# A change to a kernel

A Trainium2 kernel in raw Bass. Each change is traced through the code before it is run; then its result is given, and at the end why.

## The inputs

From the reference program:

~~~python
D_MODEL = 2048
BATCH = 1
SEQ = 256
DEPTH = 1
MEM_LEN = 256
MEM_HEADS = 4
MEM_HEAD_DIM = D_MODEL // MEM_HEADS
SC_W = D_MODEL // 4
SC_K = 3
RW_HEAD_DIM = 64
RW_W = D_MODEL // 4
RW_HEADS = RW_W // RW_HEAD_DIM
RW_LORA_W = 96
RW_LORA_A = 96
RW_LORA_G = 256
RW_DECAY_SCALE = math.exp(-0.5)
RW_LN_EPS = 64e-5
RET_HEADS = 4
RET_DK = 128
RET_DV = 2 * RET_DK
RET_CHUNK = 128
RET_LN_EPS = 1e-5
NSA_HEADS = 8
NSA_KV_HEADS = 2
NSA_DH = 64
NSA_GROUP = NSA_HEADS // NSA_KV_HEADS
CMP_LEN = 32
CMP_STRIDE = 16
CMP_HIDDEN = 256
SEL_BLOCK = 64
SEL_TOP = 16
WINDOW = 512
Q_BLOCK = 128
FFN_DIM = 5632
FFN_K = 3
ROPE_THETA = 10000.0
EPS = 1e-6
N_BRANCH = 4
SC_SIZES = (SC_W, SC_W, SC_W)
RW_SIZES = (RW_W, RW_W, RW_W, RW_LORA_W, RW_LORA_A, RW_LORA_G)
RET_SIZES = (RET_HEADS * RET_DK, RET_HEADS * RET_DK, RET_HEADS * RET_DV, RET_HEADS * RET_DV)
NSA_SIZES = (NSA_HEADS * NSA_DH,) + (NSA_KV_HEADS * NSA_DH,) * 6 + (NSA_HEADS * 3,)
GATE_SIZES = (D_MODEL,) * N_BRANCH
~~~

The reference program's inputs, by name, type and shape:

~~~text
x: float32 [1, 256, 2048]
mem: float32 [1, 256, 2048]
positions: int32 [1, 256]
ln_mix_pre: float32 [1, 2048]
ln_mix_post: float32 [1, 2048]
ln_mem_q: float32 [1, 2048]
ln_mem_kv: float32 [1, 2048]
ln_mem_post: float32 [1, 2048]
ln_ffn_pre: float32 [1, 2048]
ln_ffn_post: float32 [1, 2048]
w_in: float32 [1, 2048, 16088]
sc_conv: float32 [1, 3, 512]
rw_mu: float32 [1, 1984]
rw_w0: float32 [1, 512]
rw_w2: float32 [1, 96, 512]
rw_a0: float32 [1, 512]
rw_a2: float32 [1, 96, 512]
rw_g2: float32 [1, 256, 512]
rw_k_k: float32 [1, 512]
rw_k_a: float32 [1, 512]
rw_r_k: float32 [1, 8, 64]
rw_lnx_g: float32 [1, 512]
rw_lnx_b: float32 [1, 512]
nsa_cmp_pos: float32 [1, 2, 32, 64]
nsa_cmp_w1: float32 [1, 2, 2048, 256]
nsa_cmp_w2: float32 [1, 2, 256, 64]
w_branch: float32 [1, 2560, 2048]
w_out: float32 [1, 2048, 2048]
mem_wq: float32 [1, 2048, 2048]
mem_wkv: float32 [1, 2048, 4096]
mem_wo: float32 [1, 2048, 2048]
ffn_w_up: float32 [1, 2048, 11264]
ffn_conv_w: float32 [1, 3, 11264]
ffn_conv_b: float32 [1, 11264]
ffn_w_down: float32 [1, 5632, 2048]
~~~

## The kernel

This version passes the check below. Parts that the changes do not touch are left out, as marked.

~~~python
import math
from contextlib import ExitStack
import numpy as np
import concourse.bass as bass
from concourse import mybir
D = 2048
T = 256
P = 128
KT = D // P
MEM_HEADS, MEM_DH = 4, 512
RW_TILES, RW_CH = 4, 64
NCH = T // RW_CH
# ... lines 13 to 23 left out
def constant_columns():
# ... lines 25 to 36 left out
    cols["rot64"] = rot
# ... lines 38 to 80 left out
NVEC = sum(c for _, c in VEC)
# ... lines 82 to 99 left out
SCALED = [("shift", 0), ("shift", 1), ("shift", 2), ("shift", 3), ("shift", 4), ("sc", 0), ("sc", 1), ("sc", 2), ("sc", 3),
          ("kv", 0), ("kv", 1), ("q", 0), ("rq", 0), ("rk", 0), ("rg", 0), ("rg", 1)]
SCALED = {key: n + 1 for n, key in enumerate(SCALED)}
# ... lines 103 to 120 left out
def program(nc, A, const_dram, decay_dram, const_at, out):
    f32, i32 = mybir.dt.float32, mybir.dt.int32
    ALU, ACT, AX = mybir.AluOpType, mybir.ActivationFunctionType, mybir.AxisListType
    MUL, ADD, SUB, MAX, MIN = ALU.mult, ALU.add, ALU.subtract, ALU.max, ALU.min
    ctx = ExitStack()
    with ctx:
# ... lines 127 to 129 left out
        def sem(name):
            if name not in sems:
                sems[name] = ctx.enter_context(nc.semaphore(name))
            return sems[name]
        NC = const_dram.shape[1]
        cst = sb("cst", [P, NC])
        vec = sb("vec", [P, NVEC])
# ... lines 137 to 151 left out
        trig = part(20480, 2, 2, T)
# ... lines 153 to 155 left out
        def cc(name):
            a, n = const_at[name]
            return cst[:, a:a + n]
        def vv(name, i=0, n=1, rows=P):
            a, _ = VEC_AT[name]
            return vec[0:rows, a + i:a + i + n]
# ... lines 162 to 166 left out
        sm = ctx.enter_context(nc.psum_tensor("sm", [P, 6, 512], f32))
# ... lines 168 to 182 left out
        qn = slab(23056, 1024, T)
# ... lines 184 to 253 left out
        def bc(ap, n):
            return ap.unsqueeze(1).to_broadcast([ap.shape[0], n, ap.shape[1]])
# ... lines 256 to 263 left out
        def _(sp):
            def load_x(q):
                sp.dma_start(xT[:, 4 * q:4 * q + 4, :], A["xT"][:, 4 * q:4 * q + 4, :]).then_inc(sem(f"x_loaded{q}"), 16)
# ... lines 267 to 279 left out
            load_half(0, 0, A["w_rw"][MIX[0][1]])
            load_half(1, 0, A["w_rw"][MIX[1][1]])
            load_x(1)
            load_x(2)
            load_half(0, 1, A["w_rw"][MIX[0][1]])
            load_half(1, 1, A["w_rw"][MIX[1][1]])
# ... lines 286 to 290 left out
            for n, (what, i) in enumerate(MIX):
# ... lines 292 to 297 left out
                if n >= 2:
                    load(n, A[src][j], one)
                if n == 6:
                    sp.dma_start(posi[:, :], A["positions"].to_broadcast([P, T])).then_inc(sem("pos_loaded"), 16)
                    sp.dma_start(lora[0:96, 0:2, :], A["lora_wa"]).then_inc(sem("lora_loaded"), 16)
                    sp.dma_start(lora[:, 2:4, :], A["lora_g"]).then_inc(sem("lora_loaded"), 16)
                    sp.dma_start(arena[:, 27152:27536], A["w_cmp2"]).then_inc(sem("lora_loaded"), 16)
            for j in range(KT):
                load(M_WOUT + j, A["w_out"][j], one)
                if j == 1:
                    sp.wait_ge(sem("half_used"), 2 * (M_WOUT - 3) + 2)
                    sp.dma_start(memn, A["memT"]).then_inc(sem("mem_loaded"), 16)
                if j == 3:
                    sp.wait_ge(sem("half_used"), 2 * (M_WOUT - 3) + 2)
                    sp.dma_start(res, A["xT"]).then_inc(sem("x_loaded0"), 16)
            for j in range(KT):
                load(M_MK + j, A["w_mk"][j], one)
            for base, name, count in ((M_MV, "w_mv", 4), (M_WQ, "w_q", 4), (M_WO, "w_o", 4), (M_UP, "w_up", 22),
                                      (M_DOWN, "w_dn", 2)):
                loop(base, count, 4, [(lambda i, j=j: A[name][i * 4 + j]) for j in range(4)])
            for j in range(8, 11 * QUADS):
                if j == 12:
                    sp.wait_ge(sem("res_turned"), 16)
                    sp.dma_start(post, A["post"].to_broadcast([P, D])).then_inc(sem("post_loaded"), 16)
                load(M_DOWN + j, A["w_dn"][j], one)
# ... lines 323 to 327 left out
        def _(pe):
# ... lines 329 to 385 left out
            def merged_turned(g):
                pe.wait_ge(sem("merged"), g + 1)
                for k in range(4):
                    for s in range(2):
                        c = k % 2 * T + s * P
                        mm = pe.transpose(sm[:, 4 + k // 2, c:c + P], merged[:, s, (4 * g + k) * P:(4 * g + k + 1) * P],
                                          cc("ident"))
# ... lines 393 to 406 left out
            def compressed_sums():
                for kv in range(2):
                    pe.wait_ge(outd, AT["cmp", 0] + 3 + kv)
                    for t in range(2):
                        for l in range(2):
                            mm = pe.matmul(sm[:, 5, 256 + 60 * kv + 30 * t:286 + 60 * kv + 30 * t],
                                           hidY[kv][:, 256 * l + P * t:256 * l + P * t + P], cc("add30"),
# ... lines 414 to 457 left out
            def go(n, h=0):
                while at_half[0] < 2 * n + h:
                    mix_half(*divmod(at_half[0], 2))
                    at_half[0] += 1
            def sumsq(src, need, first, done, tiles=KT):
                for k in range(tiles):
                    if k % 4 == 0:
                        pe.wait_ge(sem(need), first + k // 4)
                    mm = pe.matmul(sm[:, 5, 0:T], cc("ones128"), src[:, k, :], start=k == 0, stop=k == tiles - 1)
                mm.then_inc(sem(done), 1)
            def per_head(fn):
                for g in range(16):
                    for h in range(2):
                        mm = fn(slice(64 * h, 64 * h + 64), (g + 8 * h) % 16)
# ... lines 472 to 481 left out
            def rw_lora():
# ... lines 483 to 485 left out
                for s in range(2):
                    mm = pe.matmul(sm[:, 5, 256 + s * 24:256 + s * 24 + 24], gsig[96:120, s * P:(s + 1) * P],
                                   cc("ident")[96:120, 96:120], start=True, stop=True)
# ... lines 489 to 504 left out
            def rw_kk():
                pe.wait_ge(sem("rw_kk_sq"), 1)
                for j in range(2):
                    mm = pe.matmul(sm[:, 2 + j, :], cc("ones64"), tmp[:, j * 512:(j + 1) * 512], start=True, stop=True)
                mm.then_inc(sem("rw_kk_mm"), 1)
            def rw_bonus():
                pe.wait_ge(sem("rw_g_out"), 1)
                pe.wait_ge(sem("rw_ready"), 1)
                for j in range(2):
                    mm = pe.matmul(sm[:, j, :], cc("ones64"), Zr[:, j * 512:(j + 1) * 512], start=True, stop=True)
# ... lines 515 to 545 left out
            def four(base, off, fn):
                rows = [slice(64 * h, 64 * h + 64) for h in range(2)]
# ... lines 548 to 579 left out
            def rw_mean():
                pe.wait_ge(sem("rw_y_out"), NCH)
                for j in range(2):
                    mm = pe.matmul(sm[:, j, :], cc("ones64"), Yc[:, j * 512:(j + 1) * 512], start=True, stop=True)
                mm.then_inc(sem("rw_norm_mm"), 1)
            def rw_var():
                pe.wait_ge(sem("rw_ysq"), 1)
                for j in range(2):
                    mm = pe.matmul(sm[:, 2 + j, :], cc("ones64"), Xm[:, j * 512:(j + 1) * 512], start=True, stop=True)
                mm.then_inc(sem("rw_norm_mm"), 1)
            def nsa_dup():
                pe.wait_ge(sem("scaled"), SCALED["kv", 0])
                for kv in range(2):
                    for g in range(2):
                        mm = pe.matmul(sm[:, 4 + kv, g * T:(g + 1) * T], cc(f"dup{g}"), kvr[:, kv, :],
                                       start=True, stop=True)
                mm.then_inc(sem("nsa_dup_mm"), 1)
            def nsa_rot_k():
                pe.wait_ge(sem("scaled"), SCALED["kv", 1])
                pe.wait_ge(sem("nsa_blk"), 2)
                pe.matmul(sm[:, 4, 0:T], cc("rot64"), kvr[:, 2, :], start=True, stop=True)
                mm = pe.matmul(sm[:, 4, T:2 * T], cc("rot64"), kvr[:, 4, :], start=True, stop=True)
                mm.then_inc(sem("nsa_rope_mm"), 1)
            def nsa_dup_k():
                pe.wait_ge(sem("nsa_ready"), 1)
                for b in range(2):
                    for g in range(2):
                        mm = pe.matmul(sm[:, 4 + b, g * T:(g + 1) * T], cc(f"dup{g}"), kvr[:, 2 + 2 * b, :],
                                       start=True, stop=True)
                mm.then_inc(sem("nsa_dupk_mm"), 1)
            def nsa_vtok():
                pe.wait_ge(sem("nsa_kx"), 1)
                for b in range(2):
                    for s in range(2):
                        mm = pe.transpose(sm[:, 4, (2 * b + s) * P:(2 * b + s + 1) * P],
                                          kvr[:, 3 + 2 * b, s * P:(s + 1) * P], cc("ident"))
                mm.then_inc(sem("nsa_vtok_mm"), 1)
            def nsa_cmp_out():
                pe.wait_ge(sem("nsa_hid"), 1)
                pe.wait_ge(sem("nsa_hidV"), 1)
                pe.wait_ge(sem("nsa_vtok"), 1)
                for k in range(2):
                    mm = pe.matmul(sm[:, 4, 0:30], cw2k[:, k, :], hidK[:, k, :], start=k == 0, stop=k == 1)
                mm.then_inc(sem("nsa_cmp_mm"), 1)
                for g in range(2):
                    for k in range(2):
                        mm = pe.matmul(sm[0:64, 5, g * 64:g * 64 + 64],
                                       hidV[:, k, g].rearrange("p h c -> p (h c)"), cw2v[:, k, :],
                                       start=k == 0, stop=k == 1)
                mm.then_inc(sem("nsa_cmp_mm"), 1)
# ... lines 630 to 643 stand in the diff
                        mm = pe.matmul(sm[:, 4, (2 * q + s) * 30:(2 * q + s + 1) * 30], qn[:, q, s * P:(s + 1) * P],
                                       kcx[:, q // 2].rearrange("p h c -> p (h c)"), start=True, stop=True)
                mm.then_inc(sem("nsa_cmps_mm"), 1)
            def nsa_cmp_T():
                pe.wait_ge(sem("nsa_cmp_arg"), 2)
                for q in range(4):
                    for s in range(2):
                        u = 4 * q + 2 * s
                        mm = pe.transpose(sm[0:64, 4 + q // 2, (q % 2) * T + s * P:(q % 2) * T + s * P + P],
                                          pcs[:, u:u + 2].rearrange("p h c -> p (h c)"), cc("ident"))
                mm.then_inc(sem("nsa_cmpT_mm"), 1)
            def unit_scores(u):
                q, b = divmod(u, 2)
                if u:
                    pe.wait_ge(sem("nsa_p"), u)
                else:
                    pe.wait_ge(sem("rw_yc"), 2)
                k = kx[:, b, q // 2]
                pe.matmul(sm[:, 0, 0:256], qn[:, q, 0:P], k[:, :, 0:P], start=True, stop=True)
                pe.matmul(sm[:, 1, :], qn[:, q, P:T], k, start=True, stop=True).then_inc(sem("nsa_s_mm"), 1)
            def unit_T(u):
                pe.wait_ge(sem("nsa_p_scaled"), u + 1)
                if u:
                    pe.wait_ge(sem("nsa_pT"), u)
                for h in range(2):
                    pe.transpose(sm[:, 2, h * T:h * T + P], pu[:, h * P:(h + 1) * P], cc("ident"))
                    pe.transpose(sm[:, 2, h * T + P:h * T + T], pu[:, 256 + h * T:256 + h * T + P], cc("ident"))
                    mm = pe.transpose(sm[:, 3, h * P:(h + 1) * P], pu[:, 256 + h * T + P:256 + h * T + T], cc("ident"))
                mm.then_inc(sem("nsa_T_mm"), 1)
            def unit_pv(u):
                q, b = divmod(u, 2)
                g = q // 2
                if b == 0:
                    if q == 0:
                        pe.wait_ge(sem("nsa_pcT"), 1)
                    if q >= 2:
                        pe.wait_ge(sem("nsa_o"), q - 1)
                pe.wait_ge(sem("nsa_pT"), u + 1)
                for h in range(2):
                    r = slice(64 * h, 64 * h + 64)
# ... lines 684 to 709 left out
            def ret_sum(src, need, val, name):
                pe.wait_ge(sem(need), val)
                for h in range(4):
                    mm = pe.matmul(sm[:, 4 + h // 2, h % 2 * T:h % 2 * T + T], cc("ones128"), src[:, 2 * h, :],
# ... lines 714 to 732 left out
            for t in range(2):
                mm = pe.matmul(sm[:, 5, t * P:t * P + 64], rstd[:, t * P:(t + 1) * P], cc("ident")[:, 0:64],
# ... lines 735 to 767 left out
            go(32)
            rw_level(5)
            go(32, 1)
            rw_level2(5)
            go(33, 1)
            rw_chunk_a(0)
            go(34)
            rw_chunk_b(0)
            go(34, 1)
            rw_chunk_c(0)
            nsa_rot_k()
            go(35)
            rw_chunk_a(1)
            go(35, 1)
            rw_chunk_b(1)
            nsa_dup_k()
            go(36)
            rw_chunk_c(1)
            go(36, 1)
            rw_chunk_a(2)
            nsa_vtok()
            go(37)
            rw_chunk_b(2)
            go(37, 1)
            rw_chunk_c(2)
            go(38)
            rw_chunk_a(3)
            go(38, 1)
            rw_chunk_b(3)
            compressed_sums()
            go(39)
            rw_chunk_c(3)
            go(39, 1)
            nsa_cmp_out()
            go(40)
            rw_mean()
            go(40, 1)
# ... lines 805 to 812 stand in the diff
                go(46 + 3 * u // 2, u % 2)
                if u:
                    unit_pv(u - 1)
                unit_scores(u)
                if u == 0:
                    go(46, 1)
                    nsa_cmp_T()
                go(47 + 3 * u // 2, u % 2)
                unit_T(u)
            go(58)
            unit_pv(7)
            go(61, 1)
            ret_scores()
            go(63)
            ret_out()
            go(66)
            ret_sum(osq, "rv_mean", 1, "ret_mm")
            for g in range(1, GROUPS):
                go(M_GATES + GROUP_CHUNKS * g + 3)
                merged_turned(g - 1)
            go(NMIX)
            prod_out = sem("prod_out")
            one = lambda k, v: v
            def high_products(m, h, at, x, k0, n, dst, start, stop=False):
                pe.wait_ge(sem("hi_done"), at(2, 2 * m + h + 1))
                w = wsplit[(2 * m + h) % 4]
                for k in range(n):
                    mm = pe.matmul(dst, w[:, 0, k, :], x[:, k0 + k, :], start=start and k == 0,
                                   stop=stop and k == n - 1, skip_group_check=True)
                return mm
            def low_products(m, h, at, x, k0, n, dst, stop):
                pe.wait_ge(lo_done, at(2, 2 * m + h + 1))
                w = wsplit[(2 * m + h) % 4]
                for k in range(n):
                    mm = pe.matmul(dst[:, T:2 * T], w[:, 1, k, :], x[:, k0 + k, 0:T], start=False,
                                   stop=stop and k == n - 1, skip_group_check=True)
                return mm
# ... lines 850 to 891 left out
            def y_norm(value):
                pe.wait_ge(sem("y_acc"), value)
                pe.matmul(sm[:, 5, 0:T], cc("ones128"), acc, start=True, stop=True).then_inc(sem("norm_mm"), 1)
# ... lines 895 to 940 left out
            def turned(h):
                pe.wait_ge(sem("ma_pn"), h + 1)
                for m in range(2):
                    for s in range(2):
                        mm = pe.transpose(sm[:, 2, m * T + s * P:m * T + (s + 1) * P], pm[:, s, m * P:(m + 1) * P],
                                          cc("ident"))
# ... lines 947 to 973 left out
            pe.matmul(sm[:, 5, 0:T], cc("ones128"), acc, start=True, stop=False)
            pe.wait_ge(sem("last_sq"), 1)
            pe.matmul(sm[:, 5, 0:T], cc("ones128"), sq[:, 1, :], start=False, stop=True).then_inc(sem("norm_mm"), 1)
# ... lines 977 to 986 left out
            for q in range(4):
# ... lines 988 to 1001 left out
                for k in range(4 * q, 4 * q + 4):
                    mm = pe.matmul(sm[:, 5, 0:T], cc("ones128"), msq[:, k, :], start=k == 0, stop=k == 15)
# ... lines 1004 to 1014 left out
                    pe.wait_ge(sem("g_split"), k0 + 2)
                if c == 0 and h == 0:
                    n = 1 if s == FIRST else 2
                    if quad == 0:
                        pe.wait_ge(prod_out, R_DOWN - 2 + n)
                    else:
                        pe.wait_ge(sem("y_out"), 2 * (quad - 1) + n)
                pe.wait_ge(lo_done, 2 * m + h + 1)
                for j in range(2):
                    x = g[:, k + j, s * P:(s + 1) * P]
                    pe.matmul(bank[:, s, :], x, w[:, 0, j, :], start=k0 + j == 0, stop=False, skip_group_check=True)
                    pe.matmul(bank[:, s, :], x, w[:, 1, j, :], start=False, stop=False, skip_group_check=True)
                    mm = pe.matmul(bank[:, s, :], g[:, k + j, T + s * P:T + (s + 1) * P], w[:, 0, j, :], start=False,
                                   stop=k0 + j == FT - 1, skip_group_check=True)
                if s != FIRST:
                    mm.then_inc(half_used, 1)
                elif c == 10 and h == 1:
                    mm.then_inc(sem("y_mm"), 1)
            for quad in range(QUADS):
                for c in range(11):
                    if quad == QUADS - 1 and c >= 9:
                        continue
                    order = [(0, FIRST), (0, 1 - FIRST), (1, FIRST), (1, 1 - FIRST)]
                    if c in (0, 10):
                        order = [(0, FIRST), (1, FIRST), (0, 1 - FIRST), (1, 1 - FIRST)]
                    for h, s in order:
                        down_half(quad, c, h, s)
                    if quad == 0 and c == 0:
                        for s in range(2):
                            mm = pe.matmul(sm[:, 5, s * P:s * P + 64], root5[:, s * P:(s + 1) * P], cc("ident")[:, 0:64],
                                           start=True, stop=True)
                        mm.then_inc(sem("res_T_mm"), 1)
            for s in (FIRST, 1 - FIRST):
                for c in (9, 10):
                    for h in range(2):
                        down_half(QUADS - 1, c, h, s)
        @block.scalar
# ... lines 1052 to 1058 stand in the diff
                act.activation(rstd[:, :], sm[:, 5, 0:T], ACT.Sqrt, bias=small[:, 391:392], scale=1.0 / D) \
                   .then_inc(sem("norm_std"), 1)
            act.wait_ge(sem("eps_set"), 1)
            act.activation(small[:, 392:393], small[:, 391:392], ACT.Sqrt)
            act.wait_ge(sem("gains_loaded"), 16)
            half_loaded, half_used = [sem(f"half_loaded{i}") for i in range(4)], sem("half_used")
            one = lambda k, v: v
            def high(m, h, at, n=8):
                act.wait_ge(half_loaded[2 * (m % 2) + h], at(8, 16 * (m // 2 + 1)))
                if m >= 2:
                    act.wait_ge(half_used, at(2, 2 * m + h - 3))
                act.activation(wsplit[(2 * m + h) % 4][:, 0, 0:n, :], raw[:, m % 2, h, 0:n, :], cp)                    .then_inc(sem("hi_done"), 1)
            def x_high(q):
                act.wait_ge(sem(f"x_loaded{q}"), 16)
                for k in range(4 * q, 4 * q + 4):
                    act.activation(H[:, k, 0:T], xT[:, k, :], cp, scale=vv("ln_mix_pre", k)).then_inc(sem("hsplit_high"), 1)
# ... lines 1075 to 1090 stand in the diff
                if what in ("rv", "br", "cmp") or what == "gate" and i % 4 < 3:
                    return
                act.wait_ge(half_used, 2 * n + 2)
                if what == "gate":
                    g, unit = i // 16, i // 4 % 4
                    if g == 0 and unit == 3:
                        act.wait_ge(sem("obr_split"), 1)
                    elif unit == 0:
                        act.wait_ge(sem("merged"), g)
                    for s in range(2):
                        z = bank[:, s, :] if unit == 0 else sm[:, 2 * unit - 2 + s, :]
                        act.activation(gts[:, unit, s, :], z, ACT.Sigmoid, scale=rcol[:, s:s + 1]) \
                           .then_inc(sem("gate_out"), 1)
                    return
                act.activation(cross[:, n % 2, :], bank[:, n % 2, T:2 * T], cp).then_inc(sem("mix_cross"), 1)
            at_half = [0]
            def go(n, h=0):
                while at_half[0] < 2 * n + h:
                    k, z = divmod(at_half[0], 2)
                    at_half[0] += 1
                    if z == 0:
                        if k:
                            high(k + 1, 1, one)
                    else:
                        high(k + 2, 0, one)
                        mix_cross(k)
            def trig_sin():
                act.wait_ge(sem("trig_arg"), 1)
                act.activation(trig[:, :, :, :], trig[:, :, :, :], ACT.Sin).then_inc(sem("trig_ready"), 1)
            def rw_kk():
                act.wait_ge(sem("rw_mixed"), 1)
                for i in range(4):
                    mm = act.activation(s4(kk)[:, i, :], s4(Zk)[:, i, :], cp, scale=vv("rw_k_k", i))
                mm.then_inc(sem("rw_kk"), 1)
            def rw_kk_norm():
                act.wait_ge(sem("rw_kk_mm"), 1)
                act.activation(bonus, sm[:, 2:4, :].rearrange("p b t -> p (b t)"), ACT.Sqrt) \
                   .then_inc(sem("rw_kk"), 1)
            def rw_lora_in():
                act.wait_ge(sem("scaled"), SCALED["shift", 3])
# ... lines 1131 to 1180 left out
            def nsa_kx():
                act.wait_ge(sem("zeroed"), 5)
                act.wait_ge(sem("nsa_dupk_mm"), 1)
                for h in range(2):
                    r = slice(64 * h, 64 * h + 64)
# ... lines 1186 to 1191 left out
            def nsa_vcx():
                act.wait_ge(sem("zeroed"), 9)
                act.wait_ge(sem("nsa_cmp_mm"), 2)
                for h in range(2):
                    r = slice(32 * h, 32 * h + 32)
# ... lines 1197 to 1221 left out
                if u:
                    act.wait_ge(sem("nsa_T_mm"), u)
                for h in range(2):
                    act.activation(pu[:, h * P:(h + 1) * P], sm[:, 0, h * P:(h + 1) * P], ACT.Exp,
                                   bias=unb[:, h:h + 1], scale=NSA_SCALE, accum_out=usum[:, h:h + 1])
                for h in range(2):
                    mm = act.activation(pu[:, 256 + h * T:256 + (h + 1) * T], sm[:, 1, h * T:(h + 1) * T], ACT.Exp,
                                        bias=unb[:, 2 + h:3 + h], scale=NSA_SCALE, accum_out=usum[:, 2 + h:3 + h])
                mm.then_inc(sem("nsa_p"), 1)
            def unit_pT(u):
                act.wait_ge(sem("nsa_T_mm"), u + 1)
                if u:
                    act.wait_ge(sem("nsa_pv_mm"), u)
                act.activation(pT[:, 0:512], sm[:, 2, :], cp)
                act.activation(pT[:, 512:768], sm[:, 3, 0:256], cp).then_inc(sem("nsa_pT"), 1)
                if u % 2 == 0 and u:
                    unit_o(u // 2 - 1)
            def unit_o(q):
                act.wait_ge(sem("nsa_pv_mm"), 2 * q + 2)
                act.activation(obr_nsa[:, q, :], sm[:, 4 + q % 2, 0:T], cp).then_inc(sem("nsa_o"), 1)
            def obr_high(src, n, x, name, need):
                act.wait_ge(sem(name), need)
                act.activation(X2[:, x:x + n, 0:T], src, cp).then_inc(sem("obr_high"), 1)
            def ret_o():
                act.wait_ge(sem("ret_mm"), 2)
                act.activation(oc.rearrange("p i t -> p (i t)"), sm[:, 0:4, :].rearrange("p b t -> p (b t)"), cp) \
                   .then_inc(sem("ret_scalar"), 1)
            def ret_sq():
                act.wait_ge(sem("ret_scalar"), 1)
                act.activation(osq, oc, ACT.Square).then_inc(sem("ret_scalar"), 1)
            def ret_std():
                act.wait_ge(sem("ret_vector"), 2)
                act.activation(rstd4, rstd4, ACT.Sqrt).then_inc(sem("ret_scalar"), 1)
            def rg_silu():
                act.wait_ge(sem("scaled"), SCALED["rg", 1])
                act.activation(rg, rg, ACT.Silu).then_inc(sem("rg_silu"), 1)
            def merged_high(g):
# ... lines 1259 to 1268 stand in the diff
            rw_kk()
            go(8)
            rw_kk_norm()
            go(15)
            act.wait_ge(sem("rstd_ready"), 2)
            rw_lora_in()
            go(16)
            rw_sigmoids()
            go(17)
            rw_zg()
            go(17, 1)
            rw_exps()
            go(18, 1)
            rw_gout()
            trig_sin()
            go(24)
            rw_v_out()
            go(25)
            rw_c_out()
            go(32)
            blk_high(0)
            go(33, 1)
            blk_high(1)
            rw_rhs_out(0)
            go(34, 1)
            rw_y_out(0)
            go(35)
            rw_rhs_out(1)
            go(36)
            nsa_kx()
            rw_y_out(1)
            go(36, 1)
            rw_rhs_out(2)
            go(37)
            nsa_vt()
            go(37, 1)
# ... lines 1305 to 1455 left out
            def ffn_group(i, first, g, head):
                def inner_high(p):
                    act.wait_ge(sem("ffn_product"), i * PAIR_STEP + (2 * first + p + 1))
                    gt = slice(p, p + 1) if head else bass.ds(i * PAIR_STEP + p, 1)
                    act.activation(g[:, gt, 0:T], gtmp.unsqueeze(1), cp).then_inc(sem("g_high"), 1)
                at = lambda k, v: i * (2 * PAIR_STEP * k) + v
                def last_tap(p, s):
                    j = 4 * first + 2 * p + s
                    col = lambda w: vec[:, w + j:w + j + 1] if head else vec[:, bass.ds(i * (2 * PAIR_STEP) + (w + j), 1)]
# ... lines 1465 to 1541 left out
        def _(pool):
            count = [0]
            def link(ins):
                count[0] += 1
                ins.then_inc(sem("pool_step"), 1)
                pool.wait_ge(sem("pool_step"), count[0])
# ... lines 1548 to 1554 left out
            def difference(m):
                a, b, rows, last = SHIFTS[m]
                pool.wait_ge(sem("scaled"), SCALED["shift", m])
# ... lines 1558 to 1573 left out
            def short_conv(i):
                b, c, x, t = [scb[:, i % 2, s, :] for s in range(3)] + [sct]
                w = [vv("sc_conv", 4 * j + i) for j in range(3)]
                pool.wait_ge(sem("scaled"), SCALED["sc", i])
# ... lines 1578 to 1630 left out
            def ffn_products(i, first, g, head):
                for p in range(PAIR_STEP):
# ... lines 1633 to 1638 left out
                    gt = slice(p, p + 1) if head else bass.ds(i * PAIR_STEP + p, 1)
# ... lines 1640 to 1647 left out
        def _(dve):
            count = [0]
            def link(ins):
                count[0] += 1
                ins.then_inc(sem("dve_step"), 1)
                dve.wait_ge(sem("dve_step"), count[0])
# ... lines 1654 to 1656 left out
            stt, tt, ts = dve.scalar_tensor_tensor, dve.tensor_tensor, dve.tensor_scalar
# ... lines 1658 to 1660 left out
            def scaled_quarter(dst, src, q, name, done, n):
                for k in range(4 * q, 4 * q + 4):
                    mm = stt(dst[:, k, :], src[:, k, :], vv(name, k), rstd[:, :], MUL, MUL)
# ... lines 1664 to 1669 left out
            def token_shift(m):
                a, b, rows, _ = SHIFTS[m]
                dve.wait_ge(sem("rw_diff"), m + 1)
                for i in range(a, b):
                    mm = stt(Z[0:rows, i, :], Z[0:rows, i, :], vv("rw_mu", i, rows=rows), zp[0:rows, i, 1:257], MUL, ADD)
                mm.then_inc(sem("rw_mixed"), 1)
            def evict(n):
# ... lines 1677 to 1709 left out
                elif what == "q":
                    d = qn[:, i, :]
# ... lines 1712 to 1741 left out
            def go(n, h=0):
                while at_half[0] < 2 * n + h:
                    k, z = divmod(at_half[0], 2)
                    at_half[0] += 1
                    if z == 0:
                        if k:
                            low(k + 1, 1, one)
                    else:
                        if k == AT["rv", 3]:
                            evict(k)
                            low(k + 2, 0, one)
                        else:
                            if k == AT["rv", 7]:
                                first_values(1)
                            low(k + 2, 0, one)
                            evict(k)
            def added(q):
                dve.wait_ge(sem("x_sq"), q + 1)
                link(tt(sq0[:, 0:4, :], sq0[:, 0:4, :], sq0[:, 4 * q:4 * q + 4, :], ADD))
            def x_low(q):
                for k in range(4 * q, 4 * q + 4):
                    dve.wait_ge(sem("hsplit_high"), k + 1)
                    mm = stt(H[:, k, T:2 * T], xT[:, k, :], vv("ln_mix_pre", k), H[:, k, 0:T].bitcast(f32), MUL, SUB)
                mm.then_inc(sem("hsplit_low"), 1)
            def scaled(key, last, x, n):
                dve.wait_ge(sem("chunk_out"), AT[last] + 1)
                tt(x, x, bc(rstd[0:x.shape[0], :], n), MUL).then_inc(sem("scaled"), 1)
            def scaled_shift(m):
                a, b, _, last = SHIFTS[m]
                if m == 3:
                    dve.wait_ge(sem("chunk_out"), AT[last] + 1)
                    tt(zp[0:96, 12, 1:257], zp[0:96, 12, 1:257], rstd[0:96, :], MUL)
                    tt(zp[0:120, 13, 1:257], zp[0:120, 13, 1:257], rstd[0:120, :], MUL).then_inc(sem("scaled"), 1)
                else:
                    scaled("shift", last, zp[:, a:b, 1:257], b - a)
            dve.wait_ge(sem("gains_loaded"), 16)
            x_low(0)
            low(0, 0, one)
            x_low(1)
            x_low(2)
            low(1, 0, one)
# ... lines 1783 to 1793 stand in the diff
            go(4)
            dve.wait_ge(sem("norm_std"), 1)
            mark(dve.reciprocal(rstd[:, :], rstd[:, :]), "rstd_ready", 1)
            scaled_shift(0)
            go(5)
            token_shift(0)
            def reciprocals(x, i, n=1):
                for k in range(i, i + n):
                    mm = dve.reciprocal(x[:, k * T:(k + 1) * T], x[:, k * T:(k + 1) * T])
                return mm
            go(8)
            scaled_shift(1)
            go(8, 1)
            dve.wait_ge(sem("rw_kk"), 2)
            link(ts(bonus, bonus, 1e-12, None, MAX))
            reciprocals(bonus, 0)
            go(9)
            token_shift(1)
            reciprocals(bonus, 1)
            go(9, 1)
            reciprocals(bonus, 2)
            go(10)
            link(reciprocals(bonus, 3))
            go(10, 1)
            mark(tt(kk, kk, bonus, MUL), "rw_cum", 1)
            tf = trig[:, :, :, :].rearrange("p a b t -> p (a b t)")
            kf = kmul.rearrange("p a b t -> p (a b t)")
            go(11)
            dve.wait_ge(sem("rstd_turned"), 1)
            dve.tensor_copy(rcol, sm[:, 5, 0:2 * P].rearrange("p (s t) -> p s t", s=2)[:, :, 0]).then_inc(sem("rstd_ready"), 1)
            dve.wait_ge(sem("pos_loaded"), 16)
            dve.wait_ge(sem("consts_loaded"), 16)
            link(dve.tensor_copy(posf[:, :], posi[:, :]))
            ts(trig[:, 0], bc(posf[:, :], 2), cc("inv_ret"), None, MUL)
            go(11, 1)
            link(ts(trig[:, 1], bc(posf[:, :], 2), cc("inv_nsa"), None, MUL))
            go(12)
            ts(kmul[:, :, 0], trig[:, :, 0], 1 / (2 * math.pi), 0.25, MUL, ADD)
            link(ts(kmul[:, :, 1], trig[:, :, 1], 1 / (2 * math.pi), None, MUL))
# ... lines 1833 to 1841 left out
            link(stt(tf, kf, -TWO_PI[0], tf, MUL, ADD))
# ... lines 1843 to 1845 left out
            link(stt(tf, kf, -TWO_PI[1], tf, MUL, ADD))
            go(15, 1)
            link(stt(tf, kf, -TWO_PI[2], tf, MUL, ADD))
# ... lines 1849 to 1865 left out
            mark(stt(Zk, tmp, 1.0, Zk, ADD, MUL), "rw_cum", 4)
# ... lines 1867 to 1872 left out
            for i in range(4):
                mm = stt(s4(Zr)[:, i, :], s4(Zr)[:, i, :], vv("rw_r_k", i), s4(Zk)[:, i, :], MUL, MUL)
# ... lines 1875 to 1877 left out
            scaled("sc", ("sc", 2), scb[:, 0], 3)
# ... lines 1879 to 1885 left out
            def masked(dst, src, name):
                return tt(g16(dst), src, bc(cc(name), 16), MUL)
# ... lines 1888 to 1892 left out
            stt(g16(M1), quarter[:, :, 1, :], -1.0, bc(cc("incl"), 16), MUL, MUL)
# ... lines 1894 to 1896 left out
            tt(g16(Xm), bc(cc("eye64"), 16), g16(P1), SUB)
            scaled("sc", ("sc", 5), scb[:, 1], 3)
# ... lines 1899 to 1907 left out
            mark(tt(g16(Zm), bc(cc("eye64"), 16), g16(Zm), SUB), "rw_x_ready", 1)
# ... lines 1909 to 1911 left out
            scaled("sc", ("sc", 8), scb[:, 0], 3)
# ... lines 1913 to 1922 left out
            def nsa_blocks(kv):
                dve.wait_ge(sem("nsa_dup_mm"), 1)
                src = sm[:, 4 + kv, :].rearrange("p (g c l o) -> p g c l o", g=2, l=8, o=2)
                for o in range(2):
                    r = slice(64 * o, 64 * o + 64)
# ... lines 1928 to 1933 left out
                mm.then_inc(sem("nsa_blk"), 1)
            def blk_low(kv):
                dve.wait_ge(sem("blk_high"), kv + 1)
                tt(blk_parts[kv][:, :, 1, :], blk_sum[:, kv], blk_parts[kv][:, :, 0, :].bitcast(f32), SUB).then_inc(sem("blk_low"), 1)
            def u_out(c):
                dve.wait_ge(sem("rw_u_mm"), c + 1)
                dve.tensor_copy(q2(U), sm[:, 2:4, 0:128]).then_inc(sem("rw_u_out"), 1)
            q2 = lambda a: a.rearrange("p (b t) -> p b t", b=2)
            wc = WC.rearrange("p (i c) -> p i c", c=4)
            def state(c):
                dve.wait_ge(sem("rw_ds_mm"), c + 1)
                dve.wait_ge(sem("rw_y_mm"), c + 1)
                if c:
                    link(tt(q2(S0), q2(S0), sm[:, 2:4, 128:256], ADD))
                else:
                    link(dve.tensor_copy(q2(S0), sm[:, 2:4, 128:256]))
                s = S0.rearrange("p (i v) -> p i v", v=64)
                mark(tt(s, s, bl(wc[:, :, c], 64), MUL), "rw_state", c + 1)
            def rope_k():
                dve.wait_ge(sem("nsa_rope_mm"), 1)
                t = P1[:, 0:512].rearrange("p (a t) -> p a t", t=T)
                tt(t, sm[:, 4, :].rearrange("p (a t) -> p a t", t=T), bc(trig[:, 1, 1, :], 2), MUL)
                k = kvr.rearrange("p (a b) t -> p a b t", b=2)[:, 1:3, 0, :]
                link(tt(k, k, bc(trig[:, 1, 0, :], 2), MUL))
                mark(tt(k, k, t, ADD), "nsa_ready", 1)
            def kc_out():
                dve.wait_ge(sem("nsa_cmp_mm"), 1)
                mark(dve.tensor_copy(kc0, sm[:, 4, 0:30]), "nsa_ready", 2)
            def at_end(a):
                e = trig[:, 1, a, :].rearrange("p (c l) -> p c l", l=16)[:, 1:16, 15]
                return bc(e, 2)
            def kc_rope():
                dve.wait_ge(sem("nsa_rope_mm"), 2)
                two = lambda a: a.rearrange("p (g c) -> p g c", g=2)
                tt(two(krt), two(sm[:, 4, 64:94]), at_end(1), MUL)
                link(tt(two(kcr), two(kc0), at_end(0), MUL))
                link(tt(kcr, kcr, krt, ADD))
# ... lines 1971 to 1979 stand in the diff
            def cmp_arg():
                dve.wait_ge(sem("nsa_cmps_mm"), 1)
                src = sm[:, 4, 0:240].rearrange("p (q s h c) -> p q s h c", q=4, s=2, h=2)
                for s in range(2):
                    for h in range(2):
                        mm = tt(e5[:, :, s, h, :], src[:, :, s, h, :], bc(cc("cmp_neg")[:, 15 * s:15 * s + 15], 4), ADD)
                link(mm)
                link(dve.tensor_reduce(cmx, esc, AX.X, MAX))
                mark(tt(esc, esc, bl(cmx, 15), SUB), "nsa_cmp_arg", 1)
            def cmp_p():
                dve.wait_ge(sem("nsa_cmp_e"), 1)
                for s in range(2):
                    for h in range(2):
                        mm = tt(e5[:, :, s, h, :], e5[:, :, s, h, :], bc(cc("cmp_seen")[:, 15 * s:15 * s + 15], 4), MUL)
                link(mm)
                link(dve.tensor_reduce(csum, esc, AX.X, ADD))
                link(ts(csum, csum, 1e-30, None, MAX))
                link(dve.reciprocal(csum, csum))
                c4 = csum.rearrange("p (q s h) -> p q s h", q=4, s=2)
                g = gtok.rearrange("p s (q h b) -> p s q h b", h=2, b=3)
                for s in range(2):
                    mm = tt(c4[:, :, s, :], c4[:, :, s, :], g[:, s, :, :, 0], MUL)
                link(mm)
                dve.wait_ge(sem("pcs_zeroed"), 1)
                mark(tt(pcs[:, :, 0:15], esc, bl(csum, 15), MUL), "nsa_cmp_arg", 2)
            def unit_max(u):
                dve.wait_ge(sem("nsa_s_mm"), u + 1)
                two = lambda a: a.rearrange("p (h t) -> p h t", h=2)
                t0, t1 = two(sm[:, 0, 0:256]), two(sm[:, 1, :])
                tt(t0, t0, bc(cc("causal"), 2), ADD)
                link(tt(t1[:, :, P:T], t1[:, :, P:T], bc(cc("causal"), 2), ADD))
                dve.tensor_reduce(umax[:, 0:2], t0, AX.X, MAX)
                link(dve.tensor_reduce(umax[:, 2:4], t1, AX.X, MAX))
                mark(ts(unb, umax, -NSA_SCALE, None, MUL), "nsa_max", u + 1)
            def unit_scale(u):
                q, b = divmod(u, 2)
                dve.wait_ge(sem("nsa_p"), u + 1)
# ... lines 2017 to 2032 left out
            scaled("sc", ("sc", 11), scb[:, 1], 3)
# ... lines 2034 to 2038 left out
            scaled("kv", ("kv", 1), kvr[:, 0:2, :], 2)
# ... lines 2040 to 2054 left out
            scaled("kv", ("kv", 5), kvr[:, 2:6, :], 4)
# ... lines 2056 to 2074 left out
            mark(stt(Yc, flat2(0), -1.0 / 64, Yc, MUL, ADD), "rw_yc", 1)
# ... lines 2076 to 2080 left out
            scaled("q", ("q", 3), qn, 4)
# ... lines 2082 to 2106 left out
            for u in range(8):
# ... lines 2108 to 2114 left out
                if u == 4:
                    scaled("rq", ("rq", 3), rqk[:, 0:4, :], 4)
                elif u == 6:
                    scaled("rk", ("rk", 3), rqk[:, 4:8, :], 4)
            go(58)
            dve.wait_ge(sem("scaled"), SCALED["rk", 0])
            tt(rt1[:, 0:4, :], rqk[:, 0:4, :], bc(trig[:, 0, 0, :], 4), MUL)
# ... lines 2122 to 2127 left out
            tt(rt1[:, 4:8, :], rqk[:, 4:8, :], bc(trig[:, 0, 0, :], 4), MUL)
            go(59, 1)
            stt(rt2[0:64], rqk[64:128], -1.0, bc(trig[64:128, 0, 1, :], 8), MUL, MUL)
            go(60)
            link(tt(rt2[64:128], rqk[0:64], bc(trig[0:64, 0, 1, :], 8), MUL))
# ... lines 2133 to 2137 left out
            scaled("rg", ("rg", 3), rg[:, 0:4, :], 4)
# ... lines 2139 to 2150 left out
            scaled("rg", ("rg", 7), rg[:, 4:8, :], 4)
# ... lines 2152 to 2183 left out
            def ma_low(h):
                s = slice(4 * h, 4 * h + 4)
# ... lines 2186 to 2193 left out
            def low_quarter(dst, src, q, need, first, done):
                s = slice(4 * q, 4 * q + 4)
# ... lines 2196 to 2203 left out
            def y_scaled(q, y, post):
                for k in range(4 * q, 4 * q + 4):
                    mm = stt(y[:, k, :], y[:, k, :], vv(post, k), rstd[:, :], MUL, MUL)
# ... lines 2207 to 2272 left out
            def res_rooted(k, n=4):
                link(tt(res[:, k:k + n, :], res[:, k:k + n, :], bc(root5, n), MUL))
# ... lines 2275 to 2277 left out
            def res_low(k, n=4):
                for k in range(k, k + n):
                    dve.wait_ge(sem("res_high"), k + 1)
                    mm = stt(X1[:, k, T:2 * T], res[:, k, :], vv("ln_ffn_pre", k), X1[:, k, 0:T].bitcast(f32), MUL, SUB)
# ... lines 2282 to 2297 left out
            link(stt(eps5, root5, EPS, root5, MUL, MUL))
            res_low(12)
            w0, w1 = [VEC_AT["ffn_conv_w"][0] + 88 * j for j in range(2)]
            def ffn_group(i, first, head):
# ... lines 2302 to 2304 left out
                def scaled(m, s):
                    dve.wait_ge(sem("prod_out"), at(1, m - R_OFF + 1))
                    tt(rawu[:, s, :], rawu[:, s, :], rstd[:, :], MUL).then_inc(sem("ffn_scaled"), 1)
                def taps(p, s):
                    j = 4 * first + 2 * p + s
                    u, r = ub[:, p % 2, s, :], rawu[:, s, :]
                    col = lambda w: vec[:, w + j:w + j + 1] if head else vec[:, bass.ds(i * (2 * PAIR_STEP) + (w + j), 1)]
                    dve.wait_ge(sem("ffn_scaled"), at(1, j + 1))
                    dve.wait_ge(sem("ffn_last_tap"), at(1, j + 1))
                    stt(u[:, 1:T], r[:, 0:T - 1], col(w1), u[:, 1:T], MUL, ADD).then_inc(sem("ffn_tap"), 1)
                    dve.wait_ge(sem("ffn_tap"), at(2, 2 * j + 1))
                    stt(u[:, 2:T], r[:, 0:T - 2], col(w0), u[:, 2:T], MUL, ADD).then_inc(sem("ffn_tap"), 1)
                    dve.wait_ge(sem("ffn_tap"), at(2, 2 * j + 2))
                for p in range(PAIR_STEP):
# ... lines 2319 to 2321 left out
                    if head and p == 0:
# ... lines 2323 to 2326 left out
                        mark(stt(rstd[:, :], sm[:, 5, 0:T], 1.0 / D, eps5, MUL, ADD), "norm_var", 1)
                        dve.wait_ge(sem("norm_std"), 6)
                        link(dve.reciprocal(rstd[:, :], rstd[:, :]))
                        scaled(m, 0)
                        scaled(m + 1, 1)
# ... lines 2332 to 2335 left out
                    scaled(m, 0)
# ... lines 2337 to 2340 left out
                    scaled(m + 1, 1)
# ... lines 2342 to 2365 left out
            def out_piece(n):
                s, a, w = PIECES[n]
                stt(yw[:, s, a:a + w], yw[:, s, a:a + w], ymean[:, s:s + 1], resT[:, s, a:a + w], MUL, ADD) \
# ... lines 2369 to 2404 left out
def layout(x):
# ... lines 2406 to 2447 left out
    a["vec"] = np.concatenate([parts[n] for n, _ in VEC], 1)
    return {k: np.ascontiguousarray(v) for k, v in a.items()}
def kernel(**inputs):
# ... lines 2451 to 2457 left out
    A = {k: nc.dram_tensor("in_" + k, v.shape, mybir.dt.from_np(v.dtype), kind="ExternalInput").ap()
         for k, v in arrays.items()}
    out = nc.dram_tensor("out", (P, 2, D), mybir.dt.float32, kind="ExternalOutput").ap()
    program(nc, A, A["constants"], A["decay"], const_at, out)
# ... lines 2462 to 2464 left out
~~~

## The check

Each version is built for the chip and then run in the instruction-level simulator with its race detector on. The run must end, and the outputs must be finite and agree with the reference within bounds. A version can fail by a data race, a semaphore race, a deadlock, NaN or inf, wrong values, a read of memory that it has not written, or a refusal by the build. The simulator fills memory that was never written with NaN and refuses most reads of bytes that still belong to an earlier tile. The race detector takes semaphore waits and drains, with what follows from them, as order. Queue order serves between TensorE's matmuls and transposes, except in the row-tile case below; on another engine it does not order a compute instruction's write after an earlier compute instruction's read, whatever the distance. It also counts as data races, when nothing orders them, two engines on one PSUM bank and 32-partition quadrant, reads included; two matmuls from different row tiles of one tiling mode into one bank and quadrant; and two Pool instructions in which different Q7 cores both read or both write the same 16 partitions, the cores being counted from each operand's start partition. A wait on an engine's compute instruction covers its earlier compute instructions. Most reads of SBUF or PSUM bytes last written under another tensor's name are refused, padding included.

## Change 1, to the kernel above

~~~diff
--- before.py
+++ after.py
@@ -630,14 +630,8 @@
             def nsa_rot_kc():
                 pe.wait_ge(sem("nsa_ready"), 2)
                 pe.matmul(sm[:, 4, 64:94], cc("rot64"), kc0, start=True, stop=True).then_inc(sem("nsa_rope_mm"), 1)
-            def nsa_rot_q():
-                pe.wait_ge(sem("scaled"), SCALED["q", 0])
-                pe.wait_ge(sem("nsa_ready"), 3)
+            def nsa_cmp_scores():
                 pe.wait_ge(sem("nsa_vcx"), 1)
-                for j in range(2):
-                    mm = pe.matmul(sm[:, 4 + j, :], cc("rot64"), qn[:, 2 * j:2 * j + 2, :], start=True, stop=True)
-                mm.then_inc(sem("nsa_rope_mm"), 1)
-            def nsa_cmp_scores():
                 pe.wait_ge(sem("nsa_ready"), 4)
                 for q in range(4):
                     for s in range(2):
@@ -805,8 +799,6 @@
             nsa_rot_kc()
             go(41)
             rw_var()
-            go(42, 1)
-            nsa_rot_q()
             go(44)
             nsa_cmp_scores()
             for u in range(8):
@@ -1052,7 +1044,7 @@
         def _(act):
             outd = sem("chunk_out")
             act.sem_inc(sem("prod_out"), 2)
-            act.dma_start(vec[:, 0:16], A["vec"][:, 0:16]).then_inc(sem("gains_loaded"), 16)
+            act.dma_start(vec[:, :], A["vec"]).then_inc(sem("gains_loaded"), 16)
             cp, idt = ACT.Copy, ACT.Identity
             def std(k):
                 act.wait_ge(sem("norm_mm"), k)
@@ -1075,16 +1067,14 @@
             x_high(0)
             high(0, 0, one)
             high(1, 0, one)
-            act.dma_start(vec[:, 16:], A["vec"][:, 16:]).then_inc(sem("gains_loaded"), 16)
             x_high(1)
             x_high(2)
             high(0, 1, one)
             high(1, 1, one)
             x_high(3)
-            def x_square(q):
+            for q in range(4):
                 act.activation(sq0[:, 4 * q:4 * q + 4, :], xT[:, 4 * q:4 * q + 4, :], ACT.Square) \
                    .then_inc(sem("x_sq"), 1)
-            x_square(0)
             act.dma_start(cst[:, :], const_dram).then_inc(sem("consts_loaded"), 16)
             def mix_cross(n):
                 what, i = MIX[n]
@@ -1259,10 +1249,6 @@
                 act.wait_ge(sem("merged_T"), g + 1)
                 act.activation(X1[:, 4 * g:4 * g + 4, 0:T], sm[:, 4:6, :].rearrange("p b (k t) -> p (b k) t", t=T), cp) \
                    .then_inc(sem("stream_high"), 1)
-            for q in range(1, 4):
-                go((q + 1) // 2, (q + 1) % 2)
-                x_square(q)
-            act.wait_ge(sem("gains_loaded"), 32)
             go(4)
             std(1)
             go(6)
@@ -1783,11 +1769,9 @@
             x_low(3)
             low(0, 1, one)
             low(1, 1, one)
+            go(2)
             for q in range(1, 4):
-                go((q + 3) // 2, (q + 3) % 2)
                 added(q)
-            dve.wait_ge(sem("gains_loaded"), 32)
-            go(3, 1)
             link(tt(sq0[:, 0:2, :], sq0[:, 0:2, :], sq0[:, 2:4, :], ADD))
             dve.wait_ge(sem("eps_set"), 2)
             mark(tt(sq0[:, 0:1, :], sq0[:, 0:1, :], sq0[:, 1:2, :], ADD), "x_sum", 1)
@@ -1971,9 +1955,12 @@
                 dve.tensor_copy(kcx[0:64, :, 0, :], two(kcr)[0:64])
                 dve.tensor_copy(kcx[64:128, :, 1, :], two(kcr)[64:128]).then_inc(sem("nsa_ready"), 1)
             def rope_q():
-                dve.wait_ge(sem("nsa_rope_mm"), 3)
+                dve.wait_ge(sem("scaled"), SCALED["q", 0])
                 t = s4(scr)
-                tt(t, sm[:, 4:6, :].rearrange("p b (i t) -> p (b i) t", t=T), bc(trig[:, 1, 1, :], 4), MUL)
+                for r in range(0, P, 64):
+                    a, b = slice(r, r + 32), slice(r + 32, r + 64)
+                    stt(t[a], qn[b], -1.0, bc(trig[b, 1, 1, :], 4), MUL, MUL)
+                    tt(t[b], qn[a], bc(trig[a, 1, 1, :], 4), MUL)
                 link(tt(qn, qn, bc(trig[:, 1, 0, :], 4), MUL))
                 mark(tt(qn, qn, t, ADD), "nsa_ready", 4)
             e5 = esc.rearrange("p (q s h) c -> p q s h c", q=4, s=2)
~~~

### Trace

1. Hunks in order.
   - PE: `nsa_rot_q` goes (banks 4 and 5, `nsa_rope_mm`). `nsa_cmp_scores` keeps `nsa_vcx` ≥ 1 and `nsa_ready` ≥ 4.
   - PE sequence: `go(42, 1)` and the call go; `go(44)` follows `rw_var()`.
   - ACT: one DMA loads all of `vec`, with `gains_loaded` +16 once.
   - ACT: the second `vec` DMA goes; four squares into `sq0` are issued together after `x_high(3)`.
   - ACT: the spread squares and the `gains_loaded` ≥ 32 wait go.
   - DVE: `go(2)`, then three `added(q)`; the 32 wait and `go(3, 1)` go.
   - DVE: `rope_q` rotates `qn` with four partition-shifted instructions into `t = s4(scr)`.

2. `gains_loaded`. The total is now 16. The printed waits are `act.wait_ge(sem("gains_loaded"), 16)` and `dve.wait_ge(sem("gains_loaded"), 16)`, and both printed waits for 32 are removed. The single DMA now covers columns 0:16 and the rest, so value 16 means that all of `vec` has landed. The Trainium skill's DMA page says that the full 16 means all data landed. No other `gains_loaded` wait is printed, so no printed line can wait for ever on it.

3. Squares. Could the read of `xT` in the loop come before its load? `x_high(q)` waits `x_loaded{q}` ≥ 16 on ACT for q = 0, 1, 2, 3, all before the loop. Quarter q writes `sq0[:, 4q:4q+4]` and raises `x_sq` to q+1. DVE's `added(1)` needs 2, `added(2)` needs 3 and `added(3)` needs 4. ACT reaches 4 without waiting for DVE beyond what `high` already needs. The adds go through `link`, so quarter 0 is rewritten in order. What shares bytes with `sq0` is in omitted lines.

4. DVE's `go(2)`. It runs entries 0 to 3, and `go(4)` comes later, after `x_sum` is marked. `std(1)`, after ACT's `go(4)`, depends on `x_sum`. DVE reaches `x_sum` after fewer chunks than before, so the mark is no later in program order. No cycle shows.

5. `nsa_rope_mm`. The count now stops at 2: `nsa_rot_k` gives 1 and `nsa_rot_kc` gives 2. `rope_k` waits 1 and `kc_rope` waits 2. The only printed wait for 3 was in `rope_q` and is replaced by `dve.wait_ge(sem("scaled"), SCALED["q", 0])`. The producer is `scaled("q", ("q", 3), qn, 4)` on DVE itself. SCALED for q is the twelfth key, value 12, and earlier DVE code supplies it. This closes.

6. Waits lost with `nsa_rot_q`: `scaled` q, `nsa_ready` ≥ 3 and `nsa_vcx` ≥ 1. The first moves to DVE. The third moves to `nsa_cmp_scores`, which now writes bank 4 columns 0:240. The last reads of bank 4 before it are `kc_out`'s (before `nsa_ready` 2) and `kc_rope`'s of columns 64:94 (before 3). `nsa_ready` ≥ 4 covers both, as it is the fourth increment, from the same DVE stream. Bank 5 was read by `nsa_vcx`, which is waited for. No bank conflict arises. Does `scr` hold something that PE or ACT may still read, now that DVE no longer waits for PE before writing it? Its placement and users are in omitted lines, so that stays open.

7. Legality of the new operands. For r = 0, a = 0:32 and b = 32:64; for r = 64, a = 64:96 and b = 96:128. `stt(t[a], qn[b], -1.0, bc(trig[b, 1, 1, :], 4), MUL, MUL)` has both SBUF inputs starting in quadrant b, and `tt(t[b], qn[a], bc(trig[a, 1, 1, :], 4), MUL)` has both in quadrant a. The Trainium skill's VectorE page advises the same start quadrant for two inputs, and that is met. The output may lie in another quadrant: the kernel's `stt(rt2[0:64], rqk[64:128], ...)` has that form. Shapes are [32, 4, 256] throughout.

8. Values. Each head takes 64 partitions (`slice(64 * h, 64 * h + 64)`), so halves of 32 give -upper into lower and +lower into upper. That is rotate-half, with sine rows taken from the source half. It agrees with the old product if `inv_nsa` repeats by 32 and `rot64` is rotate-half; both are built in omitted lines. No printed line contradicts it.

9. Ordering inside `rope_q`. The DVE stream runs:
   - I1: `stt(t[0:32], qn[32:64], ...)`
   - I2: `tt(t[32:64], qn[0:32], ...)`
   - I3: `stt(t[64:96], qn[96:128], ...)`
   - I4: `tt(t[96:128], qn[64:96], ...)`
   - I5: `link(tt(qn, qn, bc(trig[:, 1, 0, :], 4), MUL))`
   - I6: `tt(qn, qn, t, ADD)`, marked.

   I1 to I4 carry no `link`, no increment and no wait. I5 writes all of `qn`, the bytes that I1 to I4 read. Is there a semaphore between? The only wait before I5 is the one on `scaled`, which precedes I1. I5's own `link` waits after I5.

10. Could the queue close it? The check says that on an engine other than TensorE queue order does not order a write after an earlier read, whatever the distance. So the write by I5 is unordered against the reads in I1 to I4. The old body had no such pair: its first `tt` read `sm[:, 4:6, :]` and `trig`, not `qn`, and `link` after the multiply served the add. `rope_k` has the same safe form. The retention rope, which does read its source for the rotation, ends that part with `link(tt(rt2[64:128], rqk[0:64], ...))`. Here the missing wait leaves a write after read on `qn`. The read of `t` in I6 is safe, since the link on I5 covers I1 to I4.

11. Weighing. The `vec` load, the semaphore totals and the PSUM banks close on printed lines, and so do the squares, but for what shares bytes with `sq0`. The reads of `qn` in I1 to I4 against the write in I5 are unordered on every schedule, and they come before any wrong number could appear. The expected failure is a data race on `qn`, reported within DVE when `rope_q` runs. The sharing of `scr` is a lesser, open risk of the same kind.

Verdict before the run: it fails with a data race (chance of passing: 10 in 100).

### Result

The version failed with a data race.

~~~text
RaceCondition: Single-core race (core 0)
WRITE(part10_58) without proper synchronization with prior op READ(part10_58) which is DVE instruction #283, but this WRITE is only synchronized with DVE instructions through #277.
Prior Instruction I-15475 : DVE TensorScalarPtr wait:S[scaled]>=12 out=[dt.float32@part10_58_set+15376:[[27600, 32], [1, 1024]]] in=[dt.float32@part10_58_set+906256:[[27600, 32], [1, 1024]], -1, dt.float32@part7_55_set+33536:[[1024, 32], [0, 4], [1, 256]]] op0=AluOpType.mult reverse0=False op1=AluOpType.mult reverse1=False apply_transpose=False is_tensor_scalar_addr=False is_scalar_tensor_tensor=True is_tensor_tensor_scan=False negate_second_output=False 
Current Instruction I-15479 : DVE TensorTensor out=[dt.float32@part10_58_set+23056:[[27600, 128], [1, 1024]]] in=[dt.float32@part10_58_set+23056:[[27600, 128], [1, 1024]], dt.float32@part7_55_set+512:[[1024, 128], [0, 4], [1, 256]]] op=AluOpType.mult  update:S[dve_step]++1
~~~

## Trying a fix

Steps 9 and 10 found it. I-15475 (#283) is I1, reading `qn[32:64]`: 906256 is 32 × 27600 + 23056. I-15479 is I5, writing `qn` at 23056, synchronized only through #277. One `link` on I4 covers I1 to I4 before I5.

~~~diff
--- before.py
+++ after.py
@@ -1961,5 +1961,6 @@
                     a, b = slice(r, r + 32), slice(r + 32, r + 64)
                     stt(t[a], qn[b], -1.0, bc(trig[b, 1, 1, :], 4), MUL, MUL)
-                    tt(t[b], qn[a], bc(trig[a, 1, 1, :], 4), MUL)
+                    mm = tt(t[b], qn[a], bc(trig[a, 1, 1, :], 4), MUL)
+                link(mm)
                 link(tt(qn, qn, bc(trig[:, 1, 0, :], 4), MUL))
                 mark(tt(qn, qn, t, ADD), "nsa_ready", 4)
~~~

The `link` waits on the last rotation, which covers the three before it, so I5 can no longer overwrite `qn` under a read. `link` keeps its own count, so `dve_step` stays consistent, and no space is added. The run had already reached `rope_q`, which speaks for the squares and the `vec` load. What remains open is a later fault: the use of `scr`, the constants behind the rotation, or bank 4. These weigh little. Chance of passing: 87 in 100.

The patched version passed the check.

The run confirms that one `link` on the last rotation orders all four reads of `qn` before the overwrite, with values in bounds; the patched version was not run on a chip. The patch cures the fault by a real semaphore wait. It keeps every part of the change. The printed code shows no second place to mend. The `vec` load and the squares were tested only together with the rest.

## Why change 1 failed

The check's own rule decides: on an engine other than TensorE, queue order does not order a write after an earlier read, whatever the distance. Before the change the rotation's reads of `qn` were made by PE, and DVE's wait for `nsa_rope_mm` ≥ 3 covered them before DVE overwrote `qn`.

On a chip, harm looks unlikely. The VectorE page's model holds an instruction until every earlier Vector instruction has finished if its start quadrant differs from the last read or output. The fourth instruction starts its inputs in quadrant 2 and its output in quadrant 3, while the overwrite starts in quadrant 0, so it is held. The page calls this a model; not run on a chip.

The trace in hindsight. The trace's verdict was right, and by the right cause. Steps 9 and 10 decided it, and they hold.

One statement is false, without effect on the verdict: step 1 says that `nsa_cmp_scores` keeps `nsa_vcx` ≥ 1, but before the change that wait stood in `nsa_rot_q`, and it moves, as step 6 says.

Steps 3, 6 and 8 left the neighbours of `sq0`, the users of `scr`, and `inv_nsa` with `rot64` to omitted lines. The patched version keeps those lines and passes, which settles these doubts for the check, values included. The lesser risk on `scr` in step 11 is therefore not a failure there. The place of the `rope_q` call after `scaled("q", ...)` also rests on omitted lines.

To carry over. When an engine other than TensorE overwrites bytes that its own earlier instructions read, check that a semaphore wait or a drain orders all of those reads before the write. A rotation moved from PE to DVE can create such a pair where none stood before.
